# A change to a kernel

A Trainium2 kernel in raw Bass. Each change is traced through the code before it is run; then its result is given, and at the end why.

## The inputs

From the reference program:

~~~python
D_MODEL = 2048
BATCH = 1
SEQ = 256
DEPTH = 1
CHUNK = 64
N_MIXERS = 2
N_RWKV = (DEPTH + N_MIXERS - 1) // N_MIXERS
N_MAMBA = DEPTH // N_MIXERS
RWKV_HEAD = 64
RWKV_HEADS = D_MODEL // RWKV_HEAD
LORA_DECAY = 96
LORA_ICLR = 96
LORA_VALUE = 64
LORA_GATE = 256
GN_EPS = 64e-5
SSM_INNER = 2 * D_MODEL
SSM_HEAD = 64
SSM_HEADS = SSM_INNER // SSM_HEAD
SSM_GROUPS = 8
SSM_HPG = SSM_HEADS // SSM_GROUPS
SSM_STATE = 128
SSM_CONV = 4
SSM_BC = SSM_GROUPS * SSM_STATE
SSM_CONV_DIM = SSM_INNER + 2 * SSM_BC
SSM_PROJ = SSM_INNER + SSM_CONV_DIM + SSM_HEADS
FFN_HIDDEN = 5504
FFN_CONV = 3
RMS_EPS = 1e-6
N_MOD = 6
PLE_DIM = 256
ATTN_WIDTH = D_MODEL // 2
CONV_WIDTH = D_MODEL - ATTN_WIDTH
HEAD_DIM = 64
N_Q_HEADS = ATTN_WIDTH // HEAD_DIM
N_KV_HEADS = 4
GQA_GROUP = N_Q_HEADS // N_KV_HEADS
KV_WIDTH = N_KV_HEADS * HEAD_DIM
WINDOW = 128
BLOCK = 128
ROT_DIM = HEAD_DIM // 4
ROPE_THETA = 500000.0
CONV_K = 3
CONV_GROUPS = 16
EPS = 1e-6
NEG_INF = -1e30
def setup_inputs(seed=0):
    out = dict(first_inputs(seed))
    for name, value in second_inputs(seed + 1).items():
        if name != "x":
            out[name + "_2"] = value
    return out
def setup_inputs(seed=0):
    import zlib
    import numpy as np
    out = dict(_drawn_inputs(seed))
    spreads = {}
    factors = {'rwkv_w1': 4.282,
     'rwkv_w2': 4.278,
     'rwkv_a0': 3.441,
     'rwkv_ln_b': 8.0,
     'ffn_conv_b': 8.0,
     'norm_gain_2': 4.23,
     'q_norm_gain_2': 200.0,
     'k_norm_gain_2': 200.0,
     'attn_sinks_2': 64.0,
     'ple_gate_norm_gain_2': 198.5,
     'b_ple_gate_2': 200.0,
     'ple_norm_gain_2': 200.0,
     'w_ple_gate_2': 2.954}
    for name, (base, spread) in spreads.items():
        noise = np.random.default_rng([zlib.crc32(name.encode()), seed]).standard_normal(out[name].shape)
        drawn = base * np.exp(spread * noise) if base else spread * noise
        out[name] = jnp.asarray(drawn.astype(out[name].dtype))
    for name, factor in factors.items():
        out[name] = (out[name] * factor).astype(out[name].dtype)
    return out
~~~

## The kernel

This version passes the check below. Parts that the changes do not touch are left out, as marked.

~~~python
from math import exp
import numpy as np
import concourse.bass as bass
from concourse import mybir
from concourse.alu_op_type import AluOpType as ALU
ACT = mybir.ActivationFunctionType
F32 = mybir.dt.float32
F32R = mybir.dt.float32r
P = 128
T = 256
D = 2048
KT = D // P
HID = 5504
HT = HID // P
CH = 64
NC = T // CH
KB = 1024
PRM = {}
_n = 0
for _name, _w in (
    ("c", 16), ("nmpre", 16), ("nmpost", 16), ("nfpre", 16), ("nfpost", 16), ("mu", 96), ("a0", 16),
    ("k_k", 16), ("k_a", 16), ("r_k", 16), ("ln_w", 16), ("ln_b", 16), ("ada_b", 96), ("ada_t", 96),
# ... lines 23 to 27 left out
NPRM = _n
CST = {}
# ... lines 30 to 36 left out
NCST = _n
# ... lines 38 to 57 left out
    lm = []
# ... lines 59 to 90 left out
class Op:
    __slots__ = ("fn", "waits", "marked", "step", "sem", "val")
    def __init__(self, fn, waits, step):
        self.fn, self.waits, self.step, self.marked = fn, waits, step, False
        self.sem = self.val = None
class Queue:
    def __init__(self, nc, name):
        self.name, self.ops = name, []
        self.sems = [nc.alloc_semaphore(f"{name}_{i}") for i in range(4)]
    def add(self, fn, waits, step=1):
        flat = []
        stack = list(waits)
        while stack:
            w = stack.pop()
            if w is None:
                continue
            if isinstance(w, (list, tuple)):
                stack.extend(w)
            else:
                w.marked = True
                flat.append(w)
        self.last = op = Op(fn, flat, step)
        self.ops.append(op)
        return op
    def aside(self, fn):
        self.ops.append(Op(fn, [], 0))
    def count(self):
        n = s = 0
        for op in self.ops:
            if op.sem is None and op.marked:
                n += 1
                if n > 16000:
                    n, s = 1, s + 1
                op.sem, op.val = self.sems[s], n
    def emit(self, eng):
        seen = {}
# ... lines 127 to 141 left out
class Dma:
    def __init__(self, nc, name):
        self.sem, self.n = nc.alloc_semaphore(name), 0
    def start(self, q, out, in_, *waits):
        op = q.add(lambda e: e.dma_start(out, in_), waits, 16)
        self.n += 16
        op.sem, op.val, op.marked = self.sem, self.n, True
        return op
class Ring:
    def __init__(self, bufs):
        self.bufs, self.free, self.n = bufs, [[] for _ in bufs], 0
    def take(self):
        i = self.n % len(self.bufs)
        self.n += 1
        w = self.free[i]
        self.free[i] = []
        return self.bufs[i], w, self.free[i]
def interleave(*gens):
    live = list(gens)
    while live:
        for g in list(live):
            try:
                next(g)
            except StopIteration:
                live.remove(g)
def drain(g):
    for _ in g:
        pass
def program(nc, d, out=None, stop=None, dbg=None):
    PE, V, S, G, SP = (Queue(nc, n) for n in ("pe", "dve", "act", "pool", "sp"))
    base = (nc.sbuf_base + 63) // 64 * 64
    top = nc.sbuf_usable_end
    def sb(name, shape, kb, dt=F32):
        off = base + int(kb * KB)
        size = 4 * int(np.prod(shape[1:]))
        assert off + size <= top, (name, off + size - top)
        return nc.alloc_sbuf_tensor_at(name, list(shape), dt, offset=off)
    bank = [nc.alloc_psum_tensor(f"bank{i}", [P, 512], F32) for i in range(8)]
    def mm(o, l, r, start, stop_, *w):
        return PE.add(lambda e: e.matmul(o, l, r, start=start, stop=stop_), w)
    def act(o, i, f, *w, bias=0.0, scale=1.0, accum=None):
        if accum is not None:
            return S.add(lambda e: e.activation(o, i, f, bias=bias, scale=scale, accum_out=accum), w)
        if f == ACT.Copy:
            return S.add(lambda e: e.activation(o, i, f, scale=scale), w)
        return S.add(lambda e: e.activation(o, i, f, bias=bias, scale=scale), w)
    def tt(q, o, a, b, op, *w):
        return q.add(lambda e: e.tensor_tensor(o, a, b, op), w)
    def stt(q, o, a, s, b, op0, op1, *w):
        return q.add(lambda e: e.scalar_tensor_tensor(o, a, s, b, op0, op1), w)
    def ts(q, o, a, s1, s2, op0, op1, *w):
        if op1 is None:
            return q.add(lambda e: e.tensor_scalar(o, a, s1, None, op0), w)
        return q.add(lambda e: e.tensor_scalar(o, a, s1, s2, op0, op1), w)
    def copy(q, o, a, *w):
        return q.add(lambda e: e.tensor_copy(o, a), w)
    def fill(q, o, val, *w):
        return q.add(lambda e: e.memset(o, val), w)
    spot = [0.0]
    def keep(name, shape, dt=F32):
        t = sb(name, shape, spot[0], dt)
        spot[0] += (4 * int(np.prod(shape[1:])) + 31) // 32 * 32 / KB
        return t
# ... lines 205 to 209 left out
    wk = [keep(f"wk{i}", [P, T]) for i in range(7)]
    NR, NH = 4, 3
# ... lines 212 to 214 left out
    R0 = spot[0]
    def pc(name, j=0, n=1):
        return prm[:, PRM[name] + j:PRM[name] + j + n]
    def cc(name, n=1, off=0):
        return cst[:, CST[name] + off:CST[name] + off + n]
    IDN, ONE, BON = cc("idn", P), cc("one", P), cc("bon", P)
# ... lines 221 to 224 left out
        def __init__(self):
            self.items, self.ld, self.rel, self.at = [], [], [], 0
            self.hi, self.lo, self.nk, self.end = [], [], [], []
            self.dma = [Dma(nc, f"dw{i}") for i in range(NR)]
        def plan(self, w, ntiles, kt, mods=()):
            a = [(w[n][:, k * P:min(k + 8, kt) * P], min(8, kt - k)) for n in ntiles for k in range(0, kt, 8)]
            b = [(d["ada"][s_, q, :, i * 1024:(i + 1) * 1024], (s_, q, i)) for s_, q in mods for i in range(8)]
            self.items += [x for _, x in sorted([((i + 0.5) / len(a), x) for i, x in enumerate(a)] +
                                                [((i + 0.5) / len(b), x) for i, x in enumerate(b)], key=lambda y: y[0])]
# ... lines 234 to 251 left out
        def take(self):
            i = len(self.end)
            while len(self.hi) < i + NH and self.at < len(self.items):
                self.step()
            return whi[i % NH], wlo[i % NH], self.hi[i], self.lo[i], self.nk[i]
    tmod, free, madd = {}, {i: None for i in range(8)}, {"bank": 7, "t": None, "free": None, "gen": None}
# ... lines 258 to 270 left out
    def end_mod(s_, q):
        t = madd["t"]
        yield
        yield
        n, c0 = madd["bank"], s_ * 16 + q * 4
        for i in range(4):
            m = mm(bank[n][:, i:i + 1], macc[:, i * P:(i + 1) * P], ONE[:, 0:1], True, True, t, free[n])
        madd["free"] = m
        tmod[s_, q] = free[n] = tt(V, mod[:, c0:c0 + 4], bank[n][:, 0:4], abt[:, c0:c0 + 4], ALU.add, m)
    class Later:
        def __init__(self):
            self.live = []
        def start(self, g):
            self.live.append(g)
            self.go([g])
            return g
        def finish(self, g):
            while g in self.live:
                self.go([g])
        def go(self, gens):
            for g in list(gens):
                if next(g, self) is self:
                    self.live.remove(g)
        def tick(self):
            self.go(self.live)
        def flush(self):
            while self.live:
                self.tick()
    later = Later()
    def lo_on_pool(i):
        return i % 2 == 0
    W = Stream()
    def gemm(ps, free, kt, x2, x1, tx, done, step=2):
        k = 0
        while k < kt:
            hi, lo, th, tl, nk = W.take()
            for q in range(nk):
                s = slice(q * P, (q + 1) * P)
                last = k == kt - 1
                o2 = ps[:, 0:512]
                r2 = x2(k)
                if len(r2.shape) == 3:
                    o2 = o2.rearrange("p (a b) -> p a b", a=2)
                mm(o2, hi[:, s], r2, k == 0, False, th if q == 0 else None, tx[k], free if k == 0 else None)
                t = mm(ps[:, 0:T], lo[:, s], x1(k), False, last, tl if q == 0 else None)
                k += 1
                if k % step == 0 and k < kt and q < nk - 1:
                    yield
            W.end.append(t)
            yield
        done.append(t)
    def add_halves(o, ps, t, *w):
        a = act(o, ps[:, 0:T], ACT.Copy, t, *w)
        return tt(V, o, ps[:, T:512], o, ALU.add, a)
    def split_act(o_hi, o_lo, src, t, *w):
        h = act(o_hi, src, ACT.Copy, t, *w)
        l = tt(V, o_lo, src, o_hi, ALU.subtract, h)
        return [h, l]
    class Squares:
        def __init__(self, ring, free, sum_=sacc):
            self.ring, self.t, self.free, self.sum = ring, None, free, sum_
        def add(self, src, *w):
            b, fr, end = self.ring.take()
            s = act(b, src, ACT.Square, *w, *fr)
            if self.t is None:
                self.t = copy(G, self.sum[:], b, s, self.free)
            else:
                self.t = tt(G, self.sum[:], self.sum[:], b, ALU.add, s, self.t)
            end.append(self.t)
            return s
        def rstd(self, o, ps, *w):
            m = mm(ps, ONE, self.sum[:], True, True, self.t, tcst, *w)
            return m, rsqrt(o, ps, 1.0 / D, "eps6", m)
    rsq = [None]
    def rsqrt(o, src, scale, eps, t, *w):
        a = act(lnt[:], src, ACT.Ln, t, rsq[0], bias=cc(eps), scale=scale)
        rsq[0] = act(o, lnt[:], ACT.Exp, a, *w, scale=-0.5)
        return rsq[0]
# ... lines 349 to 364 left out
    vr = sb("vr", [P, 2, KT, T], R0)
    yhl = sb("yhl", [P, 2, KT, T], R0, F32R)
    xmA = sb("xmA", [P, KT, 512], R0 + 32, F32R)
    xmB = sb("xmB", [P, KT, 512], R0 + 96, F32R)
    Lc = sb("Lc", [P, KT, T], R0 + 64)
    av = sb("av", [P, KT, T], R0 + 80)
# ... lines 371 to 373 left out
    ltg = sb("ltg", [P, 2, T], R0 + 146.0625)
# ... lines 375 to 394 left out
        ps, fr, end = admm.take()
# ... lines 396 to 415 left out
    tn = [tt(V, xn[:, j, :], xn[:, j, :], rs[:], ALU.mult, trs, sq.t) for j in range(KT)]
    def vector_mix(o, xx, hj, n, j, q, *w):
        return stt(q, o, xx, pc("mu", 16 * n + j), hj, ALU.mult, ALU.add, *w)
    PW, PA_, PG = bank[4][0:96, 0:T], bank[5][0:96, 0:T], (bank[6][:, 0:T], bank[7][:, 0:T])
# ... lines 420 to 451 left out
    ttg = [act(ltg[:, i, :], PG[i], ACT.Sigmoid, m2) for i in range(2)]
# ... lines 453 to 459 left out
    gring = Ring([bank[0], bank[1]])
    madd["free"], madd["bank"], free[6] = [tn, msq], 6, ttg
    def gemm_tile(j, kt, x2, x1, tx, evac, step=2):
        ps, fr, end = gring.take()
        done = []
        for i, _ in enumerate(gemm(ps, fr, kt, x2, x1, tx, done, step)):
            if i % 2:
                later.tick()
            yield
        later.start(evac(j, ps, done[0], end))
        yield
    def gemm_phase(n, kt, x2, x1, tx, evac, step=2):
        for j in range(n):
            yield from gemm_tile(j, kt, x2, x1, tx, evac, step)
# ... lines 474 to 497 left out
    def rates():
        td = da2.start(SP, a2t[0:96, :], d["a2"], m2)
        ring = Ring([bank[4][:, 0:T], bank[5][:, 0:T]])
        for j in range(KT):
            ps, fr, end = ring.take()
            m = mm(ps, a2t[0:96, j * P:(j + 1) * P], lta[0:96, :], True, True, td, tta, *fr)
            ta_.append(act(av[:, j, :], ps, ACT.Sigmoid, m, m2, bias=pc("a0", j)))
            end.append(ta_[-1])
            yield
# ... lines 507 to 519 left out
    tv, tr = [], []
    def evac_v(j, ps, t, end):
        tv.append(add_halves(vr[:, 0, j, :], ps, t, m2))
        end.append(tv[-1])
        yield
    def evac_r(j, ps, t, end):
        tr.append(add_halves(vr[:, 1, j, :], ps, t, tL, ta_))
        end.append(tr[-1])
        yield
    txB2, txA2 = [], []
# ... lines 530 to 532 left out
    interleave(gemm_phase(KT, KT, lambda k: xmB[:, k, :], lambda k: xmB[:, k, 0:T], txB2, evac_r),
               mixes(1, xmA, txA2, v_end))
    if dbg is not None:
        dbg[:] = [("vr", vr[:], 0), ("Lc", Lc[:], 0), ("av", av[:], 0), ("xk", xmA[:], 0)]
    if stop == "p2":
        return finish()
    W.plan(d["wk"], range(KT), KT, [(2, 3)] + [(4, q) for q in range(4)] + [(3, 0)])
    spot[0] = R0 + 96
    bkr = Ring([keep(f"bk{i}", [P, NC, 2 * CH]) for i in range(2)])
    arr = Ring([keep(f"ar{i}", [P, NC, 3 * CH]) for i in range(3)])
    atr = Ring([keep(f"at{i}", [P, NC, 2, 2 * CH]) for i in range(2)])
    bnr = Ring([keep(f"bn{i}", [P, NC, 2, CH]) for i in range(2)])
    svr = Ring([keep(f"sv{i}", [P, NC, 2 * CH]) for i in range(2)])
    tur = Ring([keep(f"tu{i}", [P, 2, NC, CH]) for i in range(2)])
    nt = keep("nt", [P, NC, CH])
    pp = keep("pp", [P, NC, CH])
    mlr = Ring([keep(f"ml{i}", [P, NC, CH]) for i in range(2)])
    st = [keep(f"st{i}", [P, CH]) for i in range(2)]
    std = keep("std", [P, CH])
    rh = keep("rh", [P, CH])
    dpr = Ring([keep(f"dp{i}", [P, NC, CH + 1]) for i in range(3)])
    ysr = Ring([keep(f"ys{i}", [P, T]) for i in range(2)])
    kjr = Ring([keep(f"kj{i}", [P, T]) for i in range(2)])
    g2r = Ring([keep(f"g2{i}", [P, 2, P]) for i in range(2)])
    tA = Ring([w[:] for w in wk[0:5]])
    tD = Ring([wk[5][:], wk[6][:], keep("wk7", [P, T])[:]])
    assert spot[0] <= R0 + 146
    dg2 = [Dma(nc, f"dg2{i}") for i in range(2)]
    ph = (slice(0, CH), slice(CH, P))
    r_end = [q.last for q in (PE, V, S, G)]
    for b in arr.bufs:
        tini = copy(V, b[:, :, 2 * CH:3 * CH], cc("id2", CH).unsqueeze(1).to_broadcast([P, NC, CH]), r_end)
    for b in dpr.bufs:
        tini = fill(V, b[:, :, 0:1], 1.0)
    S.aside(lambda e: e.preload_act_table_set("natural_log_exp_and_others"))
    for i in range(2, 8):
        free[i] = [free[i], r_end]
    madd["bank"] = 2
    four = lambda ap: ap.rearrange("p (a b) -> p a b", a=NC)
    tk, kbuf, pair = [], [], [dict() for _ in range(KT)]
    tyh = [None] * KT
    def evac_k(j, ps, t, end):
        b, fr, bend = kjr.take()
        kbuf.append((b, bend))
        tk.append(add_halves(b[:], ps, t, r_end, *fr))
        end.append(tk[-1])
        yield
    def prepare(j):
        R = pair[j]
        (kj, kend), Lj, aj = kbuf[j], Lc[:, j, :], av[:, j, :]
        bk, bkf, R["bk_end"] = bkr.take()
        ar, arf, R["ar_end"] = arr.take()
        dp, dpf, R["dp_end"] = dpr.take()
        R["bk"], R["ar"], R["dp"] = bk, ar, dp
        q, qf, qe = tA.take()
        t = act(q, kj[:], ACT.Square, tk[j], *qf, scale=pc("k_k", j))
        m = mm(bank[2][:, 0:T], BON, q, True, True, t, free[2])
        qe.append(m)
        rn, rf, re_ = tA.take()
        trn = free[2] = ts(V, rn, bank[2][:, 0:T], 1e-24, None, ALU.max, None, m, *rf)
        tdec = act(dp[:, :, 1:CH + 1], four(Lj), ACT.Exp, tini, *dpf)
        f, ff, fe = tA.take()
        tf = act(f, aj, ACT.Identity, tom, *ff, bias=omka[:, j:j + 1], scale=pc("k_a", j))
        tinv = act(Lj, Lj, ACT.Exp, tdec, scale=-1.0)
        yield
        t = act(lnt[:], rn, ACT.Ln, trn, rsq[0])
        trn = rsq[0] = act(rn, lnt[:], ACT.Exp, t, scale=-0.5)
        tae = tt(G, aj, aj, Lj, ALU.mult, tinv, tf)
        ke, kf, kee = tA.take()
        tke = tt(G, ke, kj[:], Lj, ALU.mult, tinv, tk[j], *kf)
        trd = tt(V, ar[:, :, CH:2 * CH], four(vr[:, 1, j, :]), dp[:, :, 1:CH + 1], ALU.mult, tdec, *arf)
        yield
        kn, nf, ne = tA.take()
        tkn = stt(V, kn, kj[:], pc("k_k", j), rn, ALU.mult, ALU.mult, trn, *nf)
        re_.append(tkn)
        kend += [tkn, tke]
        tad = stt(V, ar[:, :, 0:CH], four(kn), -1.0, dp[:, :, 0:CH], ALU.mult, ALU.mult, tkn)
        tkb = []
        for h in range(2):
            b, k = slice(h * CH, (h + 1) * CH), slice((1 - h) * CH, (2 - h) * CH)
            tkb.append(tt(V, bk[ph[h], :, k], four(ke[ph[h], :]), four(f[ph[h], :]), ALU.mult, tke, *bkf))
            tkb.append(tt(V, bk[ph[h], :, b], four(kn[ph[h], :]), four(aj[ph[h], :]), ALU.mult, tkn, tae))
        kee.append(tkb)
        fe.append(tkb)
        ne += [tad, tkb]
        q, qf, qe = tA.take()
        t = []
        for h in range(2):
            k = slice((1 - h) * CH, (2 - h) * CH)
            t.append(stt(V, four(q[ph[h], :]), ar[ph[h], :, CH:2 * CH], pc("r_k", j)[ph[h], :], bk[ph[h], :, k],
                         ALU.mult, ALU.mult, trd, tkb, *qf))
        R["ready"] = [trd, tad, tkb]
        yield
        m = mm(bank[2][:, 0:T], BON, q, True, True, t, free[2])
        qe.append(m)
        free[2] = R["bonus"] = tt(V, vr[:, 1, j, :], bank[2][:, 0:T], vr[:, 0, j, :], ALU.mult, m, trd)
        yield
    def invert(j):
        R = pair[j]
        bk, ar = R["bk"], R["ar"]
        at, atf, R["at_end"] = atr.take()
        bn, bnf, R["bn_end"] = bnr.take()
        sv, svf, R["sv_end"] = svr.take()
        tu, tuf, R["tu_end"] = tur.take()
        R["at"], R["bn"], R["sv"], R["tu"] = at, bn, sv, tu
        for t_ in range(2):
            m = mm(bank[5][:, t_ * P:(t_ + 1) * P], vr[:, 0, j, t_ * P:(t_ + 1) * P], IDN, True, True, tv[j], free[5])
        pv = bank[5][:, 0:T].rearrange("p (a b) -> p a b", a=2)
        R["sv_ready"] = []
        tz = fill(G, sv[:], 0.0, *svf)
        for h in range(2):
            hc = slice(h * CH, (h + 1) * CH)
            for o in range(2):
                free[5] = act(sv[ph[1 - h], o::2, hc], pv[ph[o], :, hc], ACT.Copy, m, tz)
            R["sv_ready"].append(free[5])
        yield
        tnt, tat = [], []
        for g in range(2):
            for h in range(2):
                B = bank[3 + h]
                for c in range(2):
                    m = mm(B[:, c * 192:(c + 1) * 192], bk[ph[h], 2 * g + c, :], ar[ph[h], 2 * g + c, :], True, True,
                           R["ready"], free[3 + h])
                pa = B[:, 0:384].rearrange("p (a b) -> p a b", a=2)
                t = tt(V, at[:, 2 * g:2 * g + 2, h, :], pa[:, :, 0:P], cc("atm", P).unsqueeze(1).to_broadcast([P, 2, P]),
                       ALU.mult, m, *atf)
                tat.append(t)
                free[3 + h] = act(bn[:, 2 * g:2 * g + 2, h, :], pa[:, :, P:192], ACT.Copy, t, *bnf)
                yield
        R["bk_end"].append(m)
        R["prod"] = [free[3], free[4]]
        for h in range(2):
            tnt.append(copy(V, nt[ph[h], :, :], at[ph[h], :, h, 0:CH], tat, free.get("nt")))
        def level(l):
            b, fr, end = mlr.take()
            t = tt(G, b[:], nt[:], cc("lm", CH, l * CH).unsqueeze(1).to_broadcast([P, NC, CH]), ALU.mult,
                    tnt, *fr)
            return b, t, end
        id4 = cc("id2", CH).unsqueeze(1).to_broadcast([P, NC, CH])
        ml, tm, mend = level(0)
        tu1 = tt(V, tu[:, 1, :, :], ml[:], id4, ALU.add, tm, *tuf)
        for c in range(NC):
            for h in range(2):
                m = mm(bank[5][ph[h], c * CH:(c + 1) * CH], ml[ph[h], c, :], cc("id2", CH)[ph[h], :], True, True, tm, free[5])
        mend += [m, tu1]
        free[5] = ttu = tt(V, tu[:, 0, :, :], four(bank[5][:, 0:T]), id4, ALU.add, m)
        nxt = level(1)
        yield
        tlast = [ttu, tu1]
        for l in range(1, 6):
            ml, tm, mend = nxt
            for c in range(NC):
                for h in range(2):
                    m = mm(bank[5][ph[h], c * CH:(c + 1) * CH], ml[ph[h], c, :], tu[ph[h], 0, c, :], True, True,
                           tm, tlast, free[5])
            mend.append(m)
            free[5] = tp = act(pp[:], four(bank[5][:, 0:T]), ACT.Copy, m, free.get("pp"))
            if l < 5:
                nxt = level(l + 1)
            else:
                free["nt"] = tm
            yield
            for c in range(NC):
                for h in range(2):
                    if l < 5:
                        mm(bank[6][ph[h], c * CH:(c + 1) * CH], tu[ph[h], 1, c, :], pp[ph[h], c, :], True, True, tp, free[6])
                    m = mm(bank[6][ph[h], T + c * CH:T + (c + 1) * CH], pp[ph[h], c, :], tu[ph[h], 1, c, :], True, True,
                           tp, free[6])
            free["pp"] = m
            if l < 5:
                flat = tu[:].rearrange("p a b c -> p (a b c)")
                tlast = tt(V, flat, bank[6][:], flat, ALU.add, m)
            else:
                tlast = tt(V, tu[:, 1, :, :], four(bank[6][:, T:512]), tu[:, 1, :, :], ALU.add, m)
            free[6] = tlast
            yield
        R["tu_ready"] = tlast
    def recur(j):
        R = pair[j]
        at, bn, sv, tu, ar, dp = R["at"], R["bn"], R["sv"], R["tu"], R["ar"], R["dp"]
        B = bank[7]
        tst = None
        ys, yf, yend = ysr.take()
        R["ys"], R["ys_end"] = ys, yend
        def outputs(c):
            if c > 0:
                for h in range(2):
                    mm(B[ph[h], T + c * CH:T + (c + 1) * CH], st[c % 2][ph[h], :], ar[ph[h], c, CH:2 * CH], True, False, free[7])
            for h in range(2):
                m = mm(B[ph[h], T + c * CH:T + (c + 1) * CH], sv[:, c, h * CH:(h + 1) * CH], at[:, c, h, CH:2 * CH], c == 0,
                       True, free[7], tsa)
            return m
        my = tsd = None
        for c in range(NC):
            if c > 0:
                my = outputs(c - 1)
                for h in range(2):
                    mm(B[ph[h], 0:CH], ar[ph[h], c, 0:CH], st[c % 2][ph[h], :], True, False, tst, free[7])
            for h in range(2):
                m = mm(B[ph[h], 0:CH], at[:, c, h, 0:CH], sv[:, c, h * CH:(h + 1) * CH], c == 0, True, R["prod"],
                       R["sv_ready"], free[7])
            t = copy(V, rh[:], B[:, 0:CH], m, free.get("rh"))
            yield
            for h in range(2):
                m = mm(B[ph[h], CH:2 * CH], tu[ph[h], 1, c, :], rh[ph[h], :], True, True, t, R["tu_ready"])
            free["rh"] = m
            tsa = free[7] = [act(sv[ph[0], c, 0:CH], B[ph[0], CH:2 * CH], ACT.Copy, m),
                             copy(V, sv[ph[1], c, CH:2 * CH], B[ph[1], CH:2 * CH], m)]
            yield
            if c < NC - 1:
                for h in range(2):
                    m = mm(B[ph[h], 192:256], bn[:, c, h, :], sv[:, c, h * CH:(h + 1) * CH], True, True, tsa)
                dc = dp[:, c, CH:CH + 1]
                if c == 0:
                    tst = ts(V, st[1][:], B[:, 192:256], dc, None, ALU.mult, None, m, free.get("st1"))
                else:
                    tst = stt(V, st[(c + 1) % 2][:], B[:, 192:256], dc, std[:], ALU.mult, ALU.add, m, tsd, my)
                free[7] = tst
                if c < NC - 2:
                    tsd = ts(V, std[:], st[(c + 1) % 2][:], dp[:, c + 1, CH:CH + 1], None, ALU.mult, None, tst)
                yield
        m = outputs(NC - 1)
        free["st1"] = m
        free[7] = R["yready"] = act(ys[:], B[:, T:512], ACT.Copy, m, *yf)
        for e in ("at_end", "bn_end", "sv_end", "tu_end", "ar_end"):
            R[e].append(m)
        R["dp_end"].append(tst)
        yield
    def finish_pair(j):
        R = pair[j]
        ys = R["ys"][:]
        gb, gf, gend = g2r.take()
        tg2 = dg2[j % 2].start(SP, gb[:], d["g2"][j].rearrange("p (a b) -> p a b", a=2), r_end, *gf)
        m = mm(bank[2][:, 0:T], BON, ys, True, True, R["yready"], free[2])
        free[2] = t1 = stt(V, ys, bank[2][:, 0:T], -1.0 / CH, ys, ALU.mult, ALU.add, m)
        yield
        sq_, sf, se = tD.take()
        t = act(sq_, ys, ACT.Square, t1, *sf)
        m = mm(bank[2][:, 0:T], BON, sq_, True, True, t, free[2])
        se.append(m)
        rg, rf, re_ = tD.take()
        trg = free[2] = rsqrt(rg, bank[2][:, 0:T], 1.0 / CH, "epsg", m, *rf)
        yn, nf, ne = tD.take()
        t = stt(V, yn, ys, pc("ln_w", j), rg, ALU.mult, ALU.mult, trg, *nf)
        re_.append(t)
        R["ys_end"].append(t)
        t = stt(V, yn, yn, pc("ln_b", j), vr[:, 1, j, :], ALU.add, ALU.add, t, R["bonus"])
        yield
        for i in range(2):
            m = mm(bank[2][:, 0:T], gb[:, i, :], ltg[:, i, :], i == 0, i == 1, tg2, ttg, free[2])
        gend.append(m)
        free[2] = t = tt(V, yn, yn, bank[2][:, 0:T], ALU.mult, m, t)
        hh = act(yhl[:, 0, j, :], yn, ACT.Copy, t, R["bonus"], R["sv_ready"])
        ll = tt(V, yhl[:, 1, j, :], yn, yhl[:, 0, j, :], ALU.subtract, hh)
        ne.append(ll)
        tyh[j] = [hh, ll]
        yield
    for i in range(KT + 4):
        gens = []
        if i < KT:
            gens.append(gemm_tile(i, KT, lambda k: xmA[:, k, :], lambda k: xmA[:, k, 0:T], txA2, evac_k, 1))
        for lag, f in ((1, prepare), (2, invert), (3, recur), (4, finish_pair)):
            if 0 <= i - lag < KT:
                gens.append(f(i - lag))
        interleave(*gens)
    if dbg is not None:
        dbg[:] = [("y", yhl[:], 0)]
    if stop == "p3":
        return finish()
    W.plan(d["wo"], range(KT), KT, [(3, q) for q in range(1, 4)])
    now = lambda: [q.last for q in (PE, V, S, G)]
    k_end = now()
    yo = sb("yo", [P, KT, T], R0 + 32)
# ... lines 806 to 811 left out
    def evac_o(j, ps, t, end):
        tyo.append(add_halves(yo[:, j, :], ps, t, k_end))
        end.append(tyo[-1])
        yield
        sq.add(yo[:, j, :], tyo[j])
        yield
# ... lines 818 to 823 left out
    def residual(src, tsrc, x, tx, g0, gname, sq_in, ps, sq_out):
        S.aside(lambda e: e.preload_act_table_set("natural_log_exp_and_others"))
        _, trs = sq_in.rstd(rs[:], ps, now())
        tg = tt(V, gcol[:], mod[:, g0:g0 + 16], pc(gname, 0, 16), ALU.mult, list(tmod.values()), now())
        res = []
        for j in range(KT):
            a = tt(V, src[:, j, :], src[:, j, :], rs[:], ALU.mult, trs, tsrc[j])
            b = stt(V, x[:, j, :], src[:, j, :], gcol[:, j:j + 1], x[:, j, :], ALU.mult, ALU.add, a, tg, tx)
            res.append(b)
            sq_out.add(x[:, j, :], b)
        return res
    sq2 = Squares(wkr, None)
    sq2.free = now()
    tx1 = residual(yo, tyo, xr, tx_, 32, "nmpost", sq, bank[2][:, 0:T], sq2)
    h2 = sb("h2", [P, KT, 512], R0 + 86, F32R)
    _, trs = sq2.rstd(rs[:], bank[2][:, 0:T], now())
# ... lines 840 to 842 left out
        b, fr, end = wkr.take()
# ... lines 844 to 861 left out
    def conv3(u, y, w, t):
        a = ts(V, y, u[:, 2:T + 2], w(2), None, ALU.mult, None, *t)
        a = stt(V, y, u[:, 1:T + 1], w(1), y, ALU.mult, ALU.add, a)
        return stt(V, y, u[:, 0:T], w(0), y, ALU.mult, ALU.add, a)
# ... lines 866 to 899 left out
    def evac_fo(j, ps, t, end):
        tfo.append(add_halves(fo[:, j, :], ps, t, g_end))
        end.append(tfo[-1])
        yield
        sq3.add(fo[:, j, :], tfo[j])
# ... lines 905 to 920 left out
        b, fr, end = wpr.take()
        td = dwp[j % 4].start(SP, b[:], d["wple"][j].rearrange("p (a b) -> p a b", a=2), z_end, *fr)
        ps, pfr, pend = ering.take()
# ... lines 924 to 933 left out
    sq4.free = now()
# ... lines 935 to 939 left out
    def scaled(x, tx, gname, *w):
        res = []
        for j in range(KT):
            b, fr, end = wkr.take()
            a = ts(V, b, x[:, j, :], pc(gname, j), None, ALU.mult, None, tx[j], *fr)
            h_ = act(xg[:, j, 0:T], b, ACT.Copy, a, *w)
            l_ = tt(V, xg[:, j, T:512], b, xg[:, j, 0:T], ALU.subtract, h_)
            res.append([h_, l_])
            end.append(l_)
        return res
    txg = scaled(xr, tx2, "ng2", z_end)
    _, trs2 = sq4.rstd(rs2t[:], bank[2][:, 0:T], now())
# ... lines 952 to 977 left out
    def scaled_evac(o, ps, t, *w):
        b, fr, end = aR.take()
        a = act(b, ps[:, 0:T], ACT.Copy, t, *fr)
        a = r = tt(V, b, ps[:, T:512], b, ALU.add, a)
        a = tt(V, o, b, rs2t[:], ALU.mult, a, trs2, *w)
        end.append(a)
        return r, a
    def normed(z, tz_, gname, o):
        sq_, f1, e1 = zR.take()
# ... lines 987 to 994 left out
        t1, f3, e3 = zR.take()
# ... lines 996 to 1024 left out
    free = {i: None for i in range(2, 7)}
    tmix = [None] * KT
    def attend(j):
        kt = j // 4
        pr = []
        for hh in range(2):
            B = bank[2 + hh]
# ... lines 1032 to 1052 left out
            B = bank[4 + hh]
# ... lines 1054 to 1060 left out
        O = bank[6]
        for hh in range(2):
# ... lines 1063 to 1068 left out
        b, fr, end = aR.take()
# ... lines 1070 to 1077 left out
        z, fr, end = zR.take()
# ... lines 1079 to 1104 left out
    def attention():
        for j in range(8):
            yield from attend(j)
# ... lines 1108 to 1119 left out
    def evac_x(j, ps, t, bend_):
        b, fr, end = wkr.take()
        a = act(b, ps[:, 0:T], ACT.Copy, t, i_end, *fr)
        r = tt(V, b, ps[:, T:512], b, ALU.add, a)
        a = tt(V, xr[:, j, :], xr[:, j, :], b, ALU.add, r, tx2)
        tx3.append(a)
        sq5.add(xr[:, j, :], a)
        c = ts(V, b, xr[:, j, :], pc("pgg", j), None, ALU.mult, None, a)
        txo.append(split_act(xg[:, j, 0:T], xg[:, j, T:512], b, c, i_end))
        end.append(txo[-1])
        bend_.append(r)
        yield
    drain(gemm_phase(KT, KT, lambda k: mix[:, k, :], lambda k: mix[:, k, 0:T], tmix, evac_x))
    _, trs3 = sq5.rstd(rs2t[:], bank[7][:, 0:T], fr7[0], now())
# ... lines 1134 to 1139 left out
        b, fr, end = wkr.take()
# ... lines 1141 to 1162 left out
def pack(inputs):
    I = {k: np.asarray(v) for k, v in inputs.items()}
# ... lines 1165 to 1169 left out
    def put(n, a):
        prm[:, PRM[n]:PRM[n] + a.shape[1]] = a
# ... lines 1172 to 1182 left out
    put("qg", np.tile(I["q_norm_gain_2"][0], 2)[:, None])
    put("kg", np.tile(I["k_norm_gain_2"][0], 2)[:, None])
    heads = np.array([[0, 4], [1, 5], [2, 6], [3, 7], [8, 12], [9, 13], [10, 14], [11, 15]]).reshape(-1)
    put("sink", np.tile(I["attn_sinks_2"][0][heads][None, :], (P, 1)))
# ... lines 1187 to 1202 left out
    hc = (heads[:, None] * 64 + np.arange(64)[None, :]).reshape(-1)
# ... lines 1204 to 1212 left out
def kernel(**inputs):
    import concourse.bacc as _bacc
    from concourse.bass_utils import run_bass_kernel_spmd as _run
    nc = _bacc.Bacc("TRN2", target_bir_lowering=False, num_devices=1)
    arrays = {f"in_{k}": v for k, v in pack(inputs).items()}
    d = {k[3:]: nc.dram_tensor(k, v.shape, F32, kind="ExternalInput").ap() for k, v in arrays.items()}
    d["out"] = nc.dram_tensor("out", (P, KT, T), F32, kind="ExternalOutput").ap()
    program(nc, d)
    r = _run(nc, [arrays], core_ids=[0])
    o = np.asarray(r.results[0]["out"])
    return np.ascontiguousarray(o.transpose(2, 1, 0).reshape(1, T, D))
~~~

## The check

Each version is built for the chip and then run in the instruction-level simulator with its race detector on. The run must end, and the outputs must be finite and agree with the reference within bounds. A version can fail by a data race, a semaphore race, a deadlock, NaN or inf, wrong values, a read of memory that it has not written, or a refusal by the build. The simulator fills memory that was never written with NaN and refuses most reads of bytes that still belong to an earlier tile.

## Change 1, to the kernel above

~~~diff
--- before.py
+++ after.py
@@ -164,6 +164,11 @@
                 next(g)
             except StopIteration:
                 live.remove(g)
+def blend(*parts):
+    for _, i in sorted(((s + 0.5) / n, i) for i, (_, n) in enumerate(parts) for s in range(n)):
+        next(parts[i][0])
+    for g, _ in parts:
+        assert next(g, parts) is parts
 def drain(g):
     for _ in g:
         pass
@@ -297,8 +302,9 @@
             while self.live:
                 self.tick()
     later = Later()
+    lo_all = [False]
     def lo_on_pool(i):
-        return i % 2 == 0
+        return lo_all[0] or i % 2 == 0
     W = Stream()
     def gemm(ps, free, kt, x2, x1, tx, done, step=2):
         k = 0
@@ -539,14 +545,13 @@
     W.plan(d["wk"], range(KT), KT, [(2, 3)] + [(4, q) for q in range(4)] + [(3, 0)])
     spot[0] = R0 + 96
     bkr = Ring([keep(f"bk{i}", [P, NC, 2 * CH]) for i in range(2)])
-    arr = Ring([keep(f"ar{i}", [P, NC, 3 * CH]) for i in range(3)])
+    arr = Ring([keep(f"ar{i}", [P, NC, 2 * CH]) for i in range(3)])
     atr = Ring([keep(f"at{i}", [P, NC, 2, 2 * CH]) for i in range(2)])
     bnr = Ring([keep(f"bn{i}", [P, NC, 2, CH]) for i in range(2)])
     svr = Ring([keep(f"sv{i}", [P, NC, 2 * CH]) for i in range(2)])
-    tur = Ring([keep(f"tu{i}", [P, 2, NC, CH]) for i in range(2)])
-    nt = keep("nt", [P, NC, CH])
-    pp = keep("pp", [P, NC, CH])
-    mlr = Ring([keep(f"ml{i}", [P, NC, CH]) for i in range(2)])
+    uur = Ring([keep(f"uu{i}", [P, NC, CH]) for i in range(2)])
+    ut, nt, pp = keep("ut", [P, NC, CH]), keep("nt", [P, NC, CH]), keep("pp", [P, NC, CH])
+    mlr = Ring([keep(f"ml{i}", [P, 2, CH]) for i in range(6)])
     st = [keep(f"st{i}", [P, CH]) for i in range(2)]
     std = keep("std", [P, CH])
     rh = keep("rh", [P, CH])
@@ -554,67 +559,71 @@
     ysr = Ring([keep(f"ys{i}", [P, T]) for i in range(2)])
     kjr = Ring([keep(f"kj{i}", [P, T]) for i in range(2)])
     g2r = Ring([keep(f"g2{i}", [P, 2, P]) for i in range(2)])
-    tA = Ring([w[:] for w in wk[0:5]])
-    tD = Ring([wk[5][:], wk[6][:], keep("wk7", [P, T])[:]])
+    tA = Ring([w[:] for w in wk[0:6]])
+    tD = Ring([wk[6][:]] + [keep(f"wk{i}", [P, T])[:] for i in (7, 8)])
     assert spot[0] <= R0 + 146
     dg2 = [Dma(nc, f"dg2{i}") for i in range(2)]
     ph = (slice(0, CH), slice(CH, P))
     r_end = [q.last for q in (PE, V, S, G)]
-    for b in arr.bufs:
-        tini = copy(V, b[:, :, 2 * CH:3 * CH], cc("id2", CH).unsqueeze(1).to_broadcast([P, NC, CH]), r_end)
     for b in dpr.bufs:
-        tini = fill(V, b[:, :, 0:1], 1.0)
+        tini = fill(V, b[:, :, 0:1], 1.0, r_end)
     S.aside(lambda e: e.preload_act_table_set("natural_log_exp_and_others"))
-    for i in range(2, 8):
+    for i in range(1, 8):
         free[i] = [free[i], r_end]
-    madd["bank"] = 2
+    gring = Ring([bank[0]])
+    gring.free[0].append(r_end)
+    madd["bank"], lo_all[0] = 2, True
     four = lambda ap: ap.rearrange("p (a b) -> p a b", a=NC)
-    tk, kbuf, pair = [], [], [dict() for _ in range(KT)]
+    two = lambda ap: ap.unsqueeze(1).to_broadcast([P, 2, ap.shape[1]])
+    flat = lambda ap: ap.rearrange("p a b -> p (a b)")
+    kbuf, pair = {}, [dict() for _ in range(KT)]
     tyh = [None] * KT
     def evac_k(j, ps, t, end):
         b, fr, bend = kjr.take()
-        kbuf.append((b, bend))
-        tk.append(add_halves(b[:], ps, t, r_end, *fr))
-        end.append(tk[-1])
+        a = add_halves(b[:], ps, t, r_end, *fr)
+        end.append(a)
+        kbuf[j] = b, a, bend
         yield
     def prepare(j):
         R = pair[j]
-        (kj, kend), Lj, aj = kbuf[j], Lc[:, j, :], av[:, j, :]
+        (kj, tk, kend), Lj, aj = kbuf[j], Lc[:, j, :], av[:, j, :]
         bk, bkf, R["bk_end"] = bkr.take()
         ar, arf, R["ar_end"] = arr.take()
         dp, dpf, R["dp_end"] = dpr.take()
         R["bk"], R["ar"], R["dp"] = bk, ar, dp
         q, qf, qe = tA.take()
-        t = act(q, kj[:], ACT.Square, tk[j], *qf, scale=pc("k_k", j))
-        m = mm(bank[2][:, 0:T], BON, q, True, True, t, free[2])
-        qe.append(m)
-        rn, rf, re_ = tA.take()
-        trn = free[2] = ts(V, rn, bank[2][:, 0:T], 1e-24, None, ALU.max, None, m, *rf)
+        tq = act(q, kj[:], ACT.Square, tk, *qf, scale=pc("k_k", j))
         tdec = act(dp[:, :, 1:CH + 1], four(Lj), ACT.Exp, tini, *dpf)
         f, ff, fe = tA.take()
         tf = act(f, aj, ACT.Identity, tom, *ff, bias=omka[:, j:j + 1], scale=pc("k_a", j))
         tinv = act(Lj, Lj, ACT.Exp, tdec, scale=-1.0)
         yield
+        m = mm(bank[2][:, 0:T], BON, q, True, True, tq, free[2])
+        qe.append(m)
+        rn, rf, re_ = tA.take()
+        trn = free[2] = ts(V, rn, bank[2][:, 0:T], 1e-24, None, ALU.max, None, m, *rf)
+        trd = tt(G, ar[:, :, CH:2 * CH], four(vr[:, 1, j, :]), dp[:, :, 1:CH + 1], ALU.mult, tdec, *arf)
+        yield
         t = act(lnt[:], rn, ACT.Ln, trn, rsq[0])
         trn = rsq[0] = act(rn, lnt[:], ACT.Exp, t, scale=-0.5)
         tae = tt(G, aj, aj, Lj, ALU.mult, tinv, tf)
         ke, kf, kee = tA.take()
-        tke = tt(G, ke, kj[:], Lj, ALU.mult, tinv, tk[j], *kf)
-        trd = tt(V, ar[:, :, CH:2 * CH], four(vr[:, 1, j, :]), dp[:, :, 1:CH + 1], ALU.mult, tdec, *arf)
+        tke = tt(G, ke, kj[:], Lj, ALU.mult, tinv, *kf)
         yield
         kn, nf, ne = tA.take()
         tkn = stt(V, kn, kj[:], pc("k_k", j), rn, ALU.mult, ALU.mult, trn, *nf)
         re_.append(tkn)
         kend += [tkn, tke]
-        tad = stt(V, ar[:, :, 0:CH], four(kn), -1.0, dp[:, :, 0:CH], ALU.mult, ALU.mult, tkn)
-        tkb = []
-        for h in range(2):
-            b, k = slice(h * CH, (h + 1) * CH), slice((1 - h) * CH, (2 - h) * CH)
-            tkb.append(tt(V, bk[ph[h], :, k], four(ke[ph[h], :]), four(f[ph[h], :]), ALU.mult, tke, *bkf))
-            tkb.append(tt(V, bk[ph[h], :, b], four(kn[ph[h], :]), four(aj[ph[h], :]), ALU.mult, tkn, tae))
+        tkb = [tt((G, V)[h], bk[ph[h], :, (1 - h) * CH:(2 - h) * CH], four(ke[ph[h], :]), four(f[ph[h], :]), ALU.mult, tke, *bkf)
+               for h in range(2)]
+        yield
+        tad = stt(V, ar[:, :, 0:CH], four(kn), -1.0, dp[:, :, 0:CH], ALU.mult, ALU.mult, tkn, *arf)
+        tkb += [tt(V, bk[ph[h], :, h * CH:(h + 1) * CH], four(kn[ph[h], :]), four(aj[ph[h], :]), ALU.mult, tkn, tae, *bkf)
+                for h in range(2)]
         kee.append(tkb)
         fe.append(tkb)
         ne += [tad, tkb]
+        yield
         q, qf, qe = tA.take()
         t = []
         for h in range(2):
@@ -627,89 +636,101 @@
         qe.append(m)
         free[2] = R["bonus"] = tt(V, vr[:, 1, j, :], bank[2][:, 0:T], vr[:, 0, j, :], ALU.mult, m, trd)
         yield
+    def tr(o, i, *w):
+        k = i.shape[0]
+        idn = IDN if k == P else cc("id2", CH)[ph[i.base_partition() // CH], :]
+        return PE.add(lambda e: e.transpose(o, i, idn), w)
+    def turn(g, uu, t):
+        o, i = flat(ut[:, 2 * g:2 * g + 2, :]), flat(uu[:, 2 * g:2 * g + 2, :])
+        return V.add(lambda e: e.transpose(o, i), [t, free.get(("ut", g))])
     def invert(j):
         R = pair[j]
         bk, ar = R["bk"], R["ar"]
         at, atf, R["at_end"] = atr.take()
         bn, bnf, R["bn_end"] = bnr.take()
         sv, svf, R["sv_end"] = svr.take()
-        tu, tuf, R["tu_end"] = tur.take()
-        R["at"], R["bn"], R["sv"], R["tu"] = at, bn, sv, tu
-        for t_ in range(2):
-            m = mm(bank[5][:, t_ * P:(t_ + 1) * P], vr[:, 0, j, t_ * P:(t_ + 1) * P], IDN, True, True, tv[j], free[5])
-        pv = bank[5][:, 0:T].rearrange("p (a b) -> p a b", a=2)
+        uu, uuf, R["uu_end"] = uur.take()
+        R["at"], R["bn"], R["sv"], R["uu"] = at, bn, sv, uu
+        tu, tt_, tp = [None, None], [None, None], [None, None]
+        tz = fill(G, sv[:], 0.0, *svf)
+        for o in range(2):
+            m = tr(bank[6][:, T + o * P:T + (o + 1) * P], vr[:, 0, j, o * P:(o + 1) * P], free[6])
+        free[6] = m
+        yield
+        pv = bank[6][:, T:512].rearrange("p (a b) -> p a b", a=2)
         R["sv_ready"] = []
-        tz = fill(G, sv[:], 0.0, *svf)
         for h in range(2):
             hc = slice(h * CH, (h + 1) * CH)
             for o in range(2):
-                free[5] = act(sv[ph[1 - h], o::2, hc], pv[ph[o], :, hc], ACT.Copy, m, tz)
-            R["sv_ready"].append(free[5])
-        yield
-        tnt, tat = [], []
+                free[6] = act(sv[ph[1 - h], o::2, hc], pv[ph[o], :, hc], ACT.Copy, m, tz)
+                R["sv_ready"].append(free[6])
+        tn, tM = [None, None], {}
+        R["prod"] = []
+        def mask(g, l):
+            b, fr, end = mlr.take()
+            t = tt(G, b[:], nt[:, 2 * g:2 * g + 2, :], two(cc("lm", CH, l * CH)), ALU.mult, tn[g], *fr)
+            if l == 5:
+                free["nt", g] = t
+            tM[g, l] = b, t, end
         for g in range(2):
+            cs_ = slice(2 * g, 2 * g + 2)
             for h in range(2):
                 B = bank[3 + h]
                 for c in range(2):
-                    m = mm(B[:, c * 192:(c + 1) * 192], bk[ph[h], 2 * g + c, :], ar[ph[h], 2 * g + c, :], True, True,
-                           R["ready"], free[3 + h])
-                pa = B[:, 0:384].rearrange("p (a b) -> p a b", a=2)
-                t = tt(V, at[:, 2 * g:2 * g + 2, h, :], pa[:, :, 0:P], cc("atm", P).unsqueeze(1).to_broadcast([P, 2, P]),
-                       ALU.mult, m, *atf)
-                tat.append(t)
-                free[3 + h] = act(bn[:, 2 * g:2 * g + 2, h, :], pa[:, :, P:192], ACT.Copy, t, *bnf)
+                    mm(B[:, c * P:(c + 1) * P], bk[ph[h], 2 * g + c, :], ar[ph[h], 2 * g + c, :], True, True, R["ready"], free[3 + h])
+                    m = tr(B[:, T + c * CH:T + (c + 1) * CH], bk[ph[h], 2 * g + c, :])
+                pa = B[:, 0:T].rearrange("p (a b) -> p a b", a=2)
+                ta = tt(V, at[:, cs_, h, :], pa, two(cc("atm", P)), ALU.mult, m, *atf)
+                free[3 + h] = act(bn[:, cs_, h, :], B[:, T:384].rearrange("p (a b) -> p a b", a=2), ACT.Copy, ta, *bnf)
+                R["prod"].append(free[3 + h])
+                tn[g] = [tn[g], act(nt[ph[h], cs_, :], at[ph[h], cs_, h, 0:CH], ACT.Copy, ta, free.get(("nt", g)))]
                 yield
+            b, fr, end = mlr.take()
+            t = tt(G, b[:], nt[:, cs_, :], two(cc("lm", CH)), ALU.mult, tn[g], *fr)
+            tu[g] = tt(G, uu[:, cs_, :], b[:], two(cc("id2", CH)), ALU.add, t, *uuf)
+            end.append(tu[g])
+            tt_[g] = turn(g, uu, tu[g])
+            mask(g, 1)
         R["bk_end"].append(m)
-        R["prod"] = [free[3], free[4]]
-        for h in range(2):
-            tnt.append(copy(V, nt[ph[h], :, :], at[ph[h], :, h, 0:CH], tat, free.get("nt")))
-        def level(l):
-            b, fr, end = mlr.take()
-            t = tt(G, b[:], nt[:], cc("lm", CH, l * CH).unsqueeze(1).to_broadcast([P, NC, CH]), ALU.mult,
-                    tnt, *fr)
-            return b, t, end
-        id4 = cc("id2", CH).unsqueeze(1).to_broadcast([P, NC, CH])
-        ml, tm, mend = level(0)
-        tu1 = tt(V, tu[:, 1, :, :], ml[:], id4, ALU.add, tm, *tuf)
-        for c in range(NC):
-            for h in range(2):
-                m = mm(bank[5][ph[h], c * CH:(c + 1) * CH], ml[ph[h], c, :], cc("id2", CH)[ph[h], :], True, True, tm, free[5])
-        mend += [m, tu1]
-        free[5] = ttu = tt(V, tu[:, 0, :, :], four(bank[5][:, 0:T]), id4, ALU.add, m)
-        nxt = level(1)
-        yield
-        tlast = [ttu, tu1]
+        def first(g, l):
+            b, t, end = tM[g, l]
+            B = bank[5 + g]
+            for c in range(2):
+                for h in range(2):
+                    m = mm(B[ph[h], c * CH:(c + 1) * CH], b[ph[h], c, :], ut[ph[h], 2 * g + c, :], True, True, t, tt_[g], free[5 + g])
+            end.append(m)
+            free["ut", g] = m
+            if l < 5:
+                mask(g, l + 1)
+            tp[g] = free[5 + g] = act(pp[:, 2 * g:2 * g + 2, :], B[:, 0:P].rearrange("p (a b) -> p a b", a=2), ACT.Copy, m,
+                                      free.get(("pp", g)))
+        def second(g, l):
+            B = bank[5 + g]
+            for c in range(2):
+                for h in range(2):
+                    m = mm(B[ph[h], P + c * CH:P + (c + 1) * CH], pp[ph[h], 2 * g + c, :], uu[ph[h], 2 * g + c, :], True, True,
+                           tp[g], tu[g], free[5 + g])
+            free["pp", g] = m
+            u = uu[:, 2 * g:2 * g + 2, :]
+            tu[g] = free[5 + g] = tt(V, u, B[:, P:2 * P].rearrange("p (a b) -> p a b", a=2), u, ALU.add, m)
+            if l < 5:
+                tt_[g] = turn(g, uu, tu[g])
         for l in range(1, 6):
-            ml, tm, mend = nxt
-            for c in range(NC):
-                for h in range(2):
-                    m = mm(bank[5][ph[h], c * CH:(c + 1) * CH], ml[ph[h], c, :], tu[ph[h], 0, c, :], True, True,
-                           tm, tlast, free[5])
-            mend.append(m)
-            free[5] = tp = act(pp[:], four(bank[5][:, 0:T]), ACT.Copy, m, free.get("pp"))
-            if l < 5:
-                nxt = level(l + 1)
-            else:
-                free["nt"] = tm
-            yield
-            for c in range(NC):
-                for h in range(2):
-                    if l < 5:
-                        mm(bank[6][ph[h], c * CH:(c + 1) * CH], tu[ph[h], 1, c, :], pp[ph[h], c, :], True, True, tp, free[6])
-                    m = mm(bank[6][ph[h], T + c * CH:T + (c + 1) * CH], pp[ph[h], c, :], tu[ph[h], 1, c, :], True, True,
-                           tp, free[6])
-            free["pp"] = m
-            if l < 5:
-                flat = tu[:].rearrange("p a b c -> p (a b c)")
-                tlast = tt(V, flat, bank[6][:], flat, ALU.add, m)
-            else:
-                tlast = tt(V, tu[:, 1, :, :], four(bank[6][:, T:512]), tu[:, 1, :, :], ALU.add, m)
-            free[6] = tlast
-            yield
-        R["tu_ready"] = tlast
+            first(0, l)
+            yield
+            if l > 1:
+                second(1, l - 1)
+            yield
+            second(0, l)
+            yield
+            first(1, l)
+            yield
+        second(1, 5)
+        R["uu_ready"] = [tu[0], tu[1]]
+        yield
     def recur(j):
         R = pair[j]
-        at, bn, sv, tu, ar, dp = R["at"], R["bn"], R["sv"], R["tu"], R["ar"], R["dp"]
+        at, bn, sv, uu, ar, dp = R["at"], R["bn"], R["sv"], R["uu"], R["ar"], R["dp"]
         B = bank[7]
         tst = None
         ys, yf, yend = ysr.take()
@@ -734,7 +755,7 @@
             t = copy(V, rh[:], B[:, 0:CH], m, free.get("rh"))
             yield
             for h in range(2):
-                m = mm(B[ph[h], CH:2 * CH], tu[ph[h], 1, c, :], rh[ph[h], :], True, True, t, R["tu_ready"])
+                m = mm(B[ph[h], CH:2 * CH], uu[ph[h], c, :], rh[ph[h], :], True, True, t, R["uu_ready"])
             free["rh"] = m
             tsa = free[7] = [act(sv[ph[0], c, 0:CH], B[ph[0], CH:2 * CH], ACT.Copy, m),
                              copy(V, sv[ph[1], c, CH:2 * CH], B[ph[1], CH:2 * CH], m)]
@@ -754,7 +775,7 @@
         m = outputs(NC - 1)
         free["st1"] = m
         free[7] = R["yready"] = act(ys[:], B[:, T:512], ACT.Copy, m, *yf)
-        for e in ("at_end", "bn_end", "sv_end", "tu_end", "ar_end"):
+        for e in ("at_end", "bn_end", "sv_end", "uu_end", "ar_end"):
             R[e].append(m)
         R["dp_end"].append(tst)
         yield
@@ -763,38 +784,44 @@
         ys = R["ys"][:]
         gb, gf, gend = g2r.take()
         tg2 = dg2[j % 2].start(SP, gb[:], d["g2"][j].rearrange("p (a b) -> p a b", a=2), r_end, *gf)
-        m = mm(bank[2][:, 0:T], BON, ys, True, True, R["yready"], free[2])
-        free[2] = t1 = stt(V, ys, bank[2][:, 0:T], -1.0 / CH, ys, ALU.mult, ALU.add, m)
+        m = mm(bank[1][:, 0:T], BON, ys, True, True, R["yready"], free[1])
+        free[1] = t1 = stt(V, ys, bank[1][:, 0:T], -1.0 / CH, ys, ALU.mult, ALU.add, m)
         yield
         sq_, sf, se = tD.take()
-        t = act(sq_, ys, ACT.Square, t1, *sf)
-        m = mm(bank[2][:, 0:T], BON, sq_, True, True, t, free[2])
+        tq = act(sq_, ys, ACT.Square, t1, *sf)
+        yield
+        m = mm(bank[1][:, 0:T], BON, sq_, True, True, tq, free[1])
         se.append(m)
         rg, rf, re_ = tD.take()
-        trg = free[2] = rsqrt(rg, bank[2][:, 0:T], 1.0 / CH, "epsg", m, *rf)
+        trg = free[1] = rsqrt(rg, bank[1][:, 0:T], 1.0 / CH, "epsg", m, *rf)
+        yield
         yn, nf, ne = tD.take()
         t = stt(V, yn, ys, pc("ln_w", j), rg, ALU.mult, ALU.mult, trg, *nf)
         re_.append(t)
         R["ys_end"].append(t)
         t = stt(V, yn, yn, pc("ln_b", j), vr[:, 1, j, :], ALU.add, ALU.add, t, R["bonus"])
-        yield
         for i in range(2):
-            m = mm(bank[2][:, 0:T], gb[:, i, :], ltg[:, i, :], i == 0, i == 1, tg2, ttg, free[2])
+            m = mm(bank[1][:, 0:T], gb[:, i, :], ltg[:, i, :], i == 0, i == 1, tg2, ttg, free[1])
         gend.append(m)
-        free[2] = t = tt(V, yn, yn, bank[2][:, 0:T], ALU.mult, m, t)
+        yield
+        free[1] = t = tt(V, yn, yn, bank[1][:, 0:T], ALU.mult, m, t)
+        yield
         hh = act(yhl[:, 0, j, :], yn, ACT.Copy, t, R["bonus"], R["sv_ready"])
-        ll = tt(V, yhl[:, 1, j, :], yn, yhl[:, 0, j, :], ALU.subtract, hh)
+        ll = tt(G, yhl[:, 1, j, :], yn, yhl[:, 0, j, :], ALU.subtract, hh)
         ne.append(ll)
         tyh[j] = [hh, ll]
         yield
+    xk2, xk1 = (lambda k: xmA[:, k, :]), (lambda k: xmA[:, k, 0:T])
     for i in range(KT + 4):
-        gens = []
+        parts = []
         if i < KT:
-            gens.append(gemm_tile(i, KT, lambda k: xmA[:, k, :], lambda k: xmA[:, k, 0:T], txA2, evac_k, 1))
-        for lag, f in ((1, prepare), (2, invert), (3, recur), (4, finish_pair)):
+            parts.append((gemm_tile(i, KT, xk2, xk1, txA2, evac_k, 1), 17))
+        for lag, f, n in ((1, prepare, 7), (2, invert, 26), (3, recur, 12), (4, finish_pair, 6)):
             if 0 <= i - lag < KT:
-                gens.append(f(i - lag))
-        interleave(*gens)
+                parts.append((f(i - lag), n))
+        blend(*parts)
+    later.flush()
+    lo_all[0] = False
     if dbg is not None:
         dbg[:] = [("y", yhl[:], 0)]
     if stop == "p3":
~~~

### Trace

1. Hunks in order.
   - `blend` steps each generator a fixed count, then asserts that it has ended.
   - `lo_all` sends every low half to G during this phase.
   - `ar` shrinks to 2*CH. `tu` becomes `uu` (2) plus a single `ut`. `ml` becomes six [P,2,CH] buffers.
   - `tA` grows to six, and `tD` is wk6, wk7, wk8.
   - The `tini` copy goes, so the dp fill takes `r_end`. `gring` has only bank 0, and `free` covers banks 1 to 7.
   - `prepare` is re-split, with `trd` and half of the first `tkb` pair on G.
   - `tr` and `turn` are new. `invert` works in two groups on banks 5 and 6, with products and transposes in banks 3 and 4.
   - `recur` reads `uu`. `finish_pair` moves to bank 1, with `ll` on G. The loop uses `blend`, then `later.flush()`.

2. Do the counts match? A wrong one stops the build.
   - `gemm_tile`, kt=16, nk=8, step=1: q=0..6 gives 7 yields, plus one after `W.end.append`, so 8 per weight item and 16 for two. The final yield makes 17.
   - `prepare`: after tinv, trd, tke, the first tkb pair, `ne +=`, `ready` and the bonus: 7.
   - `invert`: 1 after the vr transposes, 4 in the g,h loop, 5*4 in the levels, 1 last: 26.
   - `recur`: 3+3+3+2, plus 1: 12.
   - `finish_pair`: t1, tq, trg, gend, product, last: 6.
   All five equal the constants in the loop.

3. Space from R0+96, in bytes: bk 4096, ar 6144, at 8192, bn 4096, sv 4096, uu 2048, ut/nt/pp 3072, ml 3072, st/std/rh 1024, dp 3*1056=3168, ys 2048, kj 2048, g2 2048, wk7 and wk8 2048. The sum is 47200, or 46.1 KiB, so the end is R0+142.1 against the assert at R0+146.

4. Do ring ends arrive before reuse?
   - `tA` has six slots and `prepare` takes exactly six (q, f, rn, ke, kn, q). Each end is appended before the next `prepare`.
   - `mlr`: takes are L0g0→0, M(0,1)→1, L0g1→2, M(1,1)→3, M(0,2)→4, M(1,2)→5. Then M(0,3)→0, whose end `tu[0]` is present, and M(1,3)→1, whose end came in `first(0,1)`. M(0,4)→2 has its end, and M(1,4)→3 reuses M(1,1), ended in `first(1,1)`. Twelve takes per pair return to slot 0.
   - `bk` is taken at i=j+1, ended at j+2 and retaken at j+3. `ar` and `dp` (3) are ended at j+3 and retaken at j+4. `at`, `bn`, `sv`, `uu` (2) go j+2, j+3, j+4. `ys` goes j+3, j+4, j+5.
   - `gring` with one bank: `later.start(evac)` runs `evac_k` up to its yield, so `end` is filled before tile j+1 takes.

5. Removed waits. The identity copy into `ar` carried `r_end`. Now `fill(V, b[:, :, 0:1], 1.0, r_end)` carries it, and `tdec` waits on `tini`. On G, `trd` waits on `tdec`, so G has passed `r_end` before `invert(0)` fills `sv` at i=2. The vr transpose lost `tv[j]`. Its first wait, `free[6]`, holds `r_end`, and PE's sequencer passed `r_end` already through `gring.free[0]`; `tv` are V operations before `r_end`. `tke` lost `tk`: `tinv` follows `tq` on S, and `tq` waited on `tk`. Each is covered by an upstream wait.

6. `prepare` across G and V. G's h=0 `tkb` reads ke (`tke`) and f, for which G waited in `tae` on `tf`. V's h=1 half waits on `tke`, which follows that wait. `tad` reads dp, written by `tdec`; `trn` comes from a later S operation, so that is ordered. The final stt waits on `trd` and all `tkb`. The bonus overwrites vr[:,1,j] after `trd`, its G reader. Could a retake of `bk` overtake the V stt that reads it? The bonus matmul waits on that stt and PE runs matmuls in program order, so the `bk_end` matmul comes later.

7. New products. In bank 3+h, columns 0:256 hold two [P,128] products and 256:384 two transposes of bk. Input [64,128] with id2 [64,64] gives [128,64], as the old identity columns did. All writes in one bank use one row tile. The Trainium skill's PSUM page says a first-matmul flag clears bits, not data, and none of these accumulates, so earlier columns survive. V reads, then S (waits `ta`), and `free[3+h]` holds PE back until S ends: no bank collision.

8. Does `turn` give a true transpose? The Trainium skill's VectorE page says that engine transposes only 32×32 blocks independently, which would be wrong for a full 64×64 matrix. The `lm` constants are left out; six levels over 64 rows fit doubling blocks 2, 4, ..., 64, so U after level 4 is block diagonal in 32×32. `turn` runs after level 0 and for `l < 5` only, so off-diagonal blocks are zero whenever it runs. Level 5 fills them and is never turned. The values hold on that reading.

9. Algebra: old tu[:,0] was U^T and tu[:,1] was U. New `first` computes M^T U^T into pp, and `second` computes pp^T U = U M U and adds it to U. This is the same recurrence.

10. Waits of the levels. `first` waits on the mask, `tt_[g]` and `free[5+g]`. pp's act waits on `("pp", g)`, set by the previous `second`. For g=1 the order is first(1,1), second(1,1), first(1,2), up to second(1,5), never swapped. `turn` waits on `tu[g]` and `("ut", g)`, so a V operation does not rely on V issue order. For bank 6, the vr transposes wait on `free[6]` from the last `second(1,5)`, four acts read columns 256:512, and `first(1,1)` waits on the last act. `nt` is rewritten only after mask(g,5), and mask(g,5) is issued in first(g,4). All closed.

11. `finish_pair`. Between the two gate matmuls and V's product there is now a yield, but bank 1 has no other user, as `gring` holds only bank 0 and `end_mod` uses bank 2. `prepare` and `end_mod` each write and read bank 2 within one step, updating `free[2]`. `lnt` is handed over by `rsq[0]`. On G, `ll` writes yhl[:,1,j] over vr[:,1,j] bytes; it waits on `hh`, which follows V's last read. `k_end` includes G.

12. Names. `def tr` rebinds the list `tr` used by `evac_r`, but every `evac_r` body has run by then. `flat`, `two`, `uu`, `ut` are defined before use. `base_partition()` is called only for the 64-row inputs; its existence is not shown. `step` and `add_mod`, which meet `lo_all` and the flush, are left out, as are later users of `gring`.

13. Weighing. No printed line yields a fault. The riskiest new access is V's blockwise transpose into the shared `ut`. Its values are closed by `if l < 5` before `turn`, and its ordering by `[t, free.get(("ut", g))]`. The remaining doubt is the unseen stream code and the builder's acceptance of the two transposes. The forecast is a pass.

Verdict before the run: it passes the check (chance of passing: 84 in 100).

### Result

The version passed the check.

## Why change 1 passed

A near version failed with a data race:

~~~text
RaceCondition: Serialization hazard (Pool instruction with Q7 core 4 reading SBUF partitions 64-79 then Pool instruction with Q7 core 0 reading SBUF partitions 64-79): the earlier instruction is Pool instruction #110 and engine Pool is only synchronized with Pool instructions through #109 when the current instruction issues; two Q7 cores both reading, or both writing, the same 16 SBUF partitions at the same time can corrupt data and hang the Pool engine (seen on trn2 hardware). Make the Pool engine wait for the earlier instruction's completion before it issues the current one.
Earlier instruction:
[cut]
~~~

From that version to this one:

~~~diff
--- before.py
+++ after.py
@@ -615,5 +615,5 @@
         re_.append(tkn)
         kend += [tkn, tke]
-        tkb = [tt(G, bk[ph[h], :, (1 - h) * CH:(2 - h) * CH], four(ke[ph[h], :]), four(f[ph[h], :]), ALU.mult, tke, *bkf)
+        tkb = [tt((G, V)[h], bk[ph[h], :, (1 - h) * CH:(2 - h) * CH], four(ke[ph[h], :]), four(f[ph[h], :]), ALU.mult, tke, *bkf)
                for h in range(2)]
         yield
~~~

The fragile place is how `prepare` splits the `tkb` products. Their h=1 half uses `bk[ph[1], ...]`, `ke[ph[1], :]` and `f[ph[1], :]`, which start at partition 64. By the message, in a Pool compute instruction the Q7 cores count from the operand's start partition. On G, core 0 would therefore serve 64-79, while in a full-width Pool instruction core 4 serves them.

The near version put both halves on G. Its h=1 half waited on `tke`, but not on any Pool work that another generator had issued after `tke`. The message names core 4 reading 64-79, then core 0, with synchronization one instruction short. The second is the h=1 half. The first is full-width, likely a low half of a weight piece that `lo_all` sends to G, as the pair is cut. The h=0 half starts at 0 and spans 64 partitions, so it has no core 4.

`(G, V)[h]` moves the h=1 half to V. Every Pool compute instruction printed for this phase then starts at partition 0, so each partition keeps one core and Pool needs no extra wait. The rule comes from the message; the Trainium skill's GPSIMD page gives the start-0 map and says consecutive Pool instructions are no barrier between cores. A chip run is not run.

The trace in hindsight. The forecast was right. The recounts hold: yields 17, 7, 26, 12 and 6, and 47200 bytes. Steps 2 to 11 closed slots, waits and values. Step 6 came nearest the decisive line: it placed h=0 on G and h=1 on V, but checked only their data waits, never which Q7 cores serve partitions 64-127, so the pass was reached without the risk that broke the near version. Step 8 inferred the `lm` masks from left-out lines. Step 12 left `step`, `add_mod` and `base_partition()` open. The result settles that the build accepts both transposes, that the unseen stream code raised no fault under the check, and that the 32×32 turn gives acceptable values.

To carry over. When work moves to Pool on a slice that starts above partition 0, compare its Q7 core map with that of every earlier Pool instruction on the same partitions not yet waited for, reads against reads included. A wait on the data's producer does not cover Pool work issued after that producer.
